# A change to a kernel

A Trainium2 kernel in raw Bass. Each change is traced through the code before it is run; then its result is given, and at the end why.

## The inputs

From the reference program:

~~~python
D_MODEL = 2048
BATCH = 1
SEQ = 512
DEPTH = 1
DEC_BATCH = 1
DEC_SEQ = 32
PAST_LEN = 512
CHUNK = 64
CONV_DIM = D_MODEL // 2
CONV_WIDTH = 31
GLA_HEADS = 4
GLA_DK = D_MODEL // 16
GLA_DV = D_MODEL // 8
GLA_RANK = 16
GLA_TAU = 16.0
QK_DIM = GLA_HEADS * GLA_DK
V_DIM = GLA_HEADS * GLA_DV
IN_COLS = 2 * CONV_DIM + 2 * QK_DIM + 2 * V_DIM + GLA_RANK
PEER_HEADS = 8
PEER_NKEYS = 128
PEER_TOPK = 16
PEER_DKEY = 256
PEER_BLOCK = 128
N_EXPERTS = PEER_NKEYS * PEER_NKEYS
LN_EPS = 1e-5
ALPHA = (2.0 * DEPTH) ** 0.25
BETA = (8.0 * DEPTH) ** -0.25
kernel_name = 'hymba_conformer_gla_peer_stream'
_drawn_inputs = setup_inputs
def setup_inputs(seed: int = 0) -> dict:
    key = jax.random.key(seed)
    ks = jax.random.split(key, 24)
    nrm = lambda i, shape, s: jax.random.normal(ks[i], shape, jnp.float32) * s
    dsc = D_MODEL ** -0.5
    w_in = jnp.concatenate([
        nrm(0, (DEPTH, D_MODEL, CONV_DIM), dsc * BETA),
        nrm(1, (DEPTH, D_MODEL, CONV_DIM), dsc),
        nrm(2, (DEPTH, D_MODEL, 2 * QK_DIM), dsc),
        nrm(3, (DEPTH, D_MODEL, V_DIM), dsc * BETA),
        nrm(4, (DEPTH, D_MODEL, V_DIM + GLA_RANK), dsc),
    ], axis=-1)
    return {
        'x_prompt': nrm(5, (BATCH, SEQ, D_MODEL), 1.0),
        'x_sample': nrm(6, (DEC_BATCH, DEC_SEQ, D_MODEL), 1.0),
        'state_conv': nrm(7, (DEPTH, DEC_BATCH, CONV_WIDTH - 1, CONV_DIM), 0.5),
        'state_gla': nrm(8, (DEPTH, DEC_BATCH, GLA_HEADS, GLA_DK, GLA_DV), 0.5),
        'w_in': w_in,
        'conv_w': nrm(9, (DEPTH, CONV_WIDTH, CONV_DIM), CONV_WIDTH ** -0.5),
        'conv_b': nrm(10, (DEPTH, CONV_DIM), 0.02),
        'conv_ln_g': 1.0 + nrm(11, (DEPTH, CONV_DIM), 0.02),
        'conv_ln_b': nrm(12, (DEPTH, CONV_DIM), 0.02),
        'gla_gate_w': nrm(13, (DEPTH, GLA_RANK, QK_DIM), GLA_RANK ** -0.5),
        'gla_gate_b': 1.0 + nrm(14, (DEPTH, QK_DIM), 0.1),
        'gla_norm_g': 1.0 + nrm(15, (DEPTH, V_DIM), 0.02),
        'w_out': nrm(16, (DEPTH, D_MODEL, D_MODEL), dsc * BETA),
        'ln1_g': 1.0 + nrm(17, (DEPTH, D_MODEL), 0.02),
        'ln1_b': nrm(18, (DEPTH, D_MODEL), 0.02),
        'peer_w_query': nrm(19, (DEPTH, D_MODEL, PEER_HEADS * PEER_DKEY), dsc),
        'peer_sub_keys': nrm(20, (DEPTH, PEER_HEADS, 2, PEER_NKEYS, PEER_DKEY // 2), (PEER_DKEY // 2) ** -0.5),
        'peer_u': nrm(21, (DEPTH, N_EXPERTS, D_MODEL), dsc),
        'peer_v': nrm(22, (DEPTH, N_EXPERTS, D_MODEL), BETA),
        'ln2_g': 1.0 + nrm(23, (DEPTH, D_MODEL), 0.02),
        'ln2_b': jax.random.normal(jax.random.fold_in(key, 99), (DEPTH, D_MODEL), jnp.float32) * 0.02,
    }
def setup_inputs(seed=0):
    import zlib
    import numpy as np
    out = dict(_drawn_inputs(seed))
    spreads = {}
    factors = {'conv_ln_g': 3.089,
     'conv_ln_b': 3.152,
     'gla_norm_g': 3.164,
     'ln2_g': 2.882,
     'ln2_b': 2.846}
    for name, (base, spread) in spreads.items():
        noise = np.random.default_rng([zlib.crc32(name.encode()), seed]).standard_normal(out[name].shape)
        drawn = base * np.exp(spread * noise) if base else spread * noise
        out[name] = __import__('jax').numpy.asarray(drawn.astype(out[name].dtype))
    for name, factor in factors.items():
        out[name] = (out[name] * factor).astype(out[name].dtype)
    return out
~~~

## The kernel

This version passes the check below. Parts that the changes do not touch are left out, as marked.

~~~python
from contextlib import ExitStack
import numpy as np
import concourse.bass as bass
from concourse import mybir
from concourse.alu_op_type import AluOpType as ALU
F32 = mybir.dt.float32
F32R = mybir.dt.float32r
U32 = mybir.dt.uint32
I32 = mybir.dt.int32
ACT = mybir.ActivationFunctionType
AX = mybir.AxisListType.X
P = 128
TP, TS = 512, 32
T = TP + TS
TH = T // 2
D = 2048
KT = D // P
CONV, CW = 1024, 31
CT = CONV // P
NPAD = CW - 1
EXT = NPAD + TP + NPAD + TS
YL = EXT - NPAD
HEADS, DK, DV, RANK = 4, 128, 256, 16
TAU = 16.0
CH = 64
NC = TP // CH
PH, NKEY, TOPK = 8, 128, 16
TT = 5
EG = 8
NG = NKEY // EG
GC = 32
NGC = T // GC
EPS = 1e-5
ALPHA = 2.0 ** 0.25
AHEAD = 2
LEVELS = (32, 16, 8, 4, 2, 1)
class Counts:
    def __init__(self, eng):
        self.eng, self.base, self.loops = eng, {}, []
    def value(self, sem):
        v = self.base.get(sem.name, 0)
        for reg, per in self.loops:
            if per.get(sem.name, 0):
                v = reg * per[sem.name] + v
        return v
    def inc(self, ins, sem):
        ins.then_inc(sem, 1)
        self.base[sem.name] = self.base.get(sem.name, 0) + 1
    def done(self, ins, sem):
        self.inc(ins, sem)
        self.eng.wait_ge(sem, self.value(sem))
    def lag(self, ins, sem):
        self.inc(ins, sem)
        self.eng.wait_ge(sem, self.value(sem) - 1)
    def loop(self, n, per):
        return _Loop(self, n, per)
class _Loop:
    def __init__(self, c, n, per):
        self.c, self.n, self.per = c, n, {s.name: k for s, k in per.items()}
    def __enter__(self):
        self.fori = self.c.eng.Fori(0, self.n)
        reg = self.fori.__enter__()
        self.before = dict(self.c.base)
        self.c.loops.append((reg, self.per))
        return reg
    def __exit__(self, *e):
        self.c.loops.pop()
        if e[0] is None:
            for name in set(self.c.base) | set(self.per):
                got = self.c.base.get(name, 0) - self.before.get(name, 0)
                assert got == self.per.get(name, 0), (name, got, self.per.get(name, 0))
                self.c.base[name] = self.before.get(name, 0) + self.n * got
        return self.fori.__exit__(*e)
def program(nc, xT, w_in, w_f, w_out, w_q, u_t, v_t, conv_state, conv_w, conv_vec, gla_state,
# ... lines 75 to 77 left out
    with ctx:
        lo0 = -(-nc.sbuf_base // 32) * 32
        def at(name, shape, dt, off):
            return nc.alloc_sbuf_tensor_at(name, shape, dt, offset=lo0 + off)
        def sem(name):
            return ctx.enter_context(nc.semaphore(name))
        ROW = T * 4
        X0, X1 = 0, KT * ROW
        M0, M1 = 2 * KT * ROW, 3 * KT * ROW
        R0 = 4 * KT * ROW
        TILE = KT * P * 4
        C0 = R0 + 6 * TILE
# ... lines 90 to 92 left out
        r1 = at("r1", [P, KT, T], F32, X0)
        mh = at("mh", [P, KT, T], F32R, M0)
        ml = at("ml", [P, KT, T], F32R, M1)
        x_raw = at("x_raw", [P, KT, T], F32, M0)
        wraw = at("wraw", [P, 2, KT, P], F32, R0)
        wh = at("wh", [P, 2, KT, P], F32R, R0 + 2 * TILE)
# ... lines 99 to 105 left out
        lvec = at("lvec", [P, 4, KT], F32, C0 + 1696)
        wf_raw = at("wf_raw", [P, KT, RANK], F32, M1)
        z = at("z", [P, 6, T], F32, M0)
        bcum = at("bcum", [P, T], F32, M0 + 6 * ROW)
        keep = at("keep", [P, T], F32, M0 + 7 * ROW)
        state = at("state", [P, NC + 1, DV], F32, M1)
        kdN = at("kdN", [CH, NC + 1, P], F32, M1 + 9216)
        dist0 = at("dist0", [P, T], F32, M1 + 9216 + 4608)
        qe = [at(f"qe{u}", [P, T], F32, M0 + (14 + u) * ROW) for u in range(2)]
        ke = [at(f"ke{u}", [P, T], F32, M1 + (14 + u) * ROW) for u in range(2)]
        masks = at("masks", [CH, 7, CH], F32, S0)
        gw = at("gw", [RANK, HEADS, P], F32, S0 + 1792)
# ... lines 118 to 123 left out
        dist = [dist0, dist1]
        stmp = at("stmp", [CH, NC + 1, CH], F32, M1 + 9216)
        hf = at("hf", [P, CT, T], F32, M1 + CT * ROW)
        E0 = M0 + CT * ROW
        ext = at("ext", [P, 2, EXT], F32, E0)
        csum1 = at("csum1", [P, T], F32, E0 + 2 * EXT * 4)
        csum2 = at("csum2", [P, T], F32, E0 + 2 * EXT * 4 + ROW)
        E1 = E0 + 2 * EXT * 4 + 2 * ROW
        cst = at("cst", [P, CT, NPAD], F32, E1)
        cpo = at("cpo", [P, 2, CT, NPAD], F32, E1 + CT * NPAD * 4)
        assert E1 + 3 * CT * NPAD * 4 <= M0 + 14 * ROW
        yb = [at("yb0", [P, YL], F32, S0 + 6016), at("yb1", [P, YL], F32, S0 + 8320)]
        yfb = at("yfb", [P, 2, T], F32, S0 + 10624)
        csq = at("csq", [P, 2, T], F32, M1 + 14 * ROW)
        yf = at("yf", [P, CT, T], F32, M1)
        sum1 = at("sum1", [P, T], F32, S0 + 9344)
        sum2 = at("sum2", [P, T], F32, S0 + 11520)
        sq = at("sq", [P, T], F32, S0 + 13696)
        tmp = [at(f"tmp{u}", [P, T], F32, S0 + 15872 + u * ROW) for u in range(2)]
        x2t = [at(f"x2t{u}", [P, T], F32, S0 + u * ROW) for u in range(4)]
        SC = 4
        qT = at("qT", [P, 2, T], F32, M0)
        skT = at("skT", [P, 2 * PH, P], F32, M0 + 2 * ROW)
        o = M1
        sc = at("sc", [P, SC, TT, P], F32, o); o += SC * TT * P * 4
        scw = at("scw", [P, TT, P], F32, o); o += TT * P * 4
        cand = at("cand", [P, TT, 256], F32, o); o += TT * 1024
        candw = at("candw", [P, TT, 256], F32, o); o += TT * 1024
        oh = at("oh", [P, TT, 16, 16], F32, o); o += TT * 1024
        sv = at("sv", [P, 2, TT, 16], F32, o); o += 640
        si = at("si", [P, 2, TT, 16], U32, o); o += 640
        sif = at("sif", [P, 2, TT, 16], F32, o); o += 640
        bs = at("bs", [P, TT, 16], F32, o); o += 320
        pos = at("pos", [P, TT, 16], U32, o); o += 320
        pab = at("pab", [P, 2, TT, 16], U32, o); o += 640
        pabf = at("pabf", [P, 2, TT, 16], F32, o); o += 640
        assert o <= M1 + KT * ROW, o - M1
        picks = at("picks", [P, 3, TT, PH, 16], F32, S0)
        gsum = at("gsum", [P, TT * PH], F32, S0 + 7680)
        picksT = at("picksT", [P, 3, T], F32, S0 + 7840)
        gate_h = at("gate_h", [P, T], F32R, S0 + 14368)
        gate_l = at("gate_l", [P, T], F32R, S0 + 14368 + ROW)
        hb = at("hb", [P, 2, 2, T], F32, M0)
        gst = at("gst", [P, P, GC], F32, M0 + 4 * ROW)
        OH = 2 * 4 * P * 4
        oneAh = at("oneAh", [P, 2, 4, P], F32R, M1)
        oneAl = at("oneAl", [P, 2, 4, P], F32R, M1 + OH)
        oneB = at("oneB", [P, 2, 4, P], F32R, M1 + 2 * OH)
        Wh = [at(f"Wh{v}", [P, EG, T], F32R, X0 + v * KT * ROW) for v in range(2)]
        Wl = [at(f"Wl{v}", [P, EG, T], F32R, X0 + v * KT * ROW + EG * ROW) for v in range(2)]
        acc = at("acc", [P, KT, T], F32, M1)
        gt = at("gt", [P, NGC, EG, GC], F32, S0)
        hg = at("hg", [P, EG, T], F32, M0 + 4 * ROW)
        wt = [at(f"wt{v}", [P, T], F32, S0 + EG * ROW + v * ROW) for v in range(2)]
        fsum1 = at("fsum1", [P, T], F32, M0)
        fsum2 = at("fsum2", [P, T], F32, M0 + ROW)
        fsq = [at(f"fsq{u}", [P, T], F32, M0 + (2 + u) * ROW) for u in range(2)]
        ps = ctx.enter_context(nc.psum_tensor("ps", [P, 8, 512], F32))
        x_in = [sem(f"x_in{i}") for i in range(4)]
        consts_in, wf_in, keys_in = sem("consts_in"), sem("wf_in"), sem("sub_keys_in")
        w_in_s = [sem("w_slot0_in"), sem("w_slot1_in")]
        whi, wlo = sem("w_hi_split"), sem("w_lo_split")
        mm = sem("tile_mm_done")
        x_hi, x_lo = sem("x_hi_split"), sem("x_lo_split")
        f_mm, f_out, z_out, ones_set = sem("f_mm"), sem("f_out"), sem("z_out"), sem("ones_set")
        dve, act = sem("dve_step"), sem("act_step")
        gz_mm, soft, gz_ra, gz_rd = sem("gate_mm"), sem("softplus"), sem("gate_read_act"), sem("gate_read_dve")
        vt_mm, vt_out, kt_mm, kt_out = sem("v_turned"), sem("v_out"), sem("k_turned"), sem("k_out")
        dist_s, decay_s, qke, sc_mm, sc_out = (
            sem("distances"), sem("decays"), sem("qk_decayed"), sem("score_mm"), sem("score_out"))
        qb_s, kd_s, p_mm, p_out, o_mm, o_out, rs_mm, head_out = (
            sem("q_from_start"), sem("k_to_end"), sem("kv_mm"), sem("states"), sem("o_mm"), sem("o_out"),
            sem("rms_mm"), sem("head_done"))
        gs_in, st_out = sem("gla_state_in"), sem("gla_state_out")
        cst_in, cst_out = sem("conv_state_in"), sem("conv_state_out")
        sg_s, glu_s, yf_s, csq_s, yf_st, cst_s, cmean_mm, stat_s, ycn_s, ysilu_s, mixh_s, mix_s, mixc_s = (
            sem("gate_sigmoid"), sem("glu_done"), sem("conv_done"), sem("conv_square"), sem("conv_stored"),
            sem("conv_sums"), sem("conv_mean_mm"), sem("conv_stats_moved"), sem("conv_normed"),
            sem("conv_silu"), sem("mix_hi"), sem("head_mix_ready"),
            sem("conv_mix_ready"))
        yf_in = [sem("conv_back0"), sem("conv_back1")]
        r_s, rsq_s, rsq_u, rst_s, rmean_mm, x2n_s, x2a_s, x2h_s, x2_s, sc_set = (
            sem("residual_ready"), sem("residual_square"), sem("residual_square_used"), sem("norm1_sums"),
            sem("norm1_mean_mm"), sem("x2_normed"), sem("x2_scaled"), sem("x2_hi"), sem("x2_ready"),
            sem("score_pad_set"))
        inv_s, root_s = sem("inverse_variance"), sem("inverse_deviation")
        q_out, s_mm, s_out, topk_s, gd_s, ge_s, picks_s, pt_mm, pt_out = (
            sem("q_out"), sem("key_scores"), sem("key_scores_out"), sem("head_picked"), sem("gate_diff"),
            sem("gate_exp"), sem("picks_ready"), sem("picks_turned"), sem("picks_turned_out"))
        oneh, g_mm, g_out = sem("one_hots"), sem("g_mm"), sem("g_out")
        g_st, h_st = sem("g_stored"), [sem("h_stored0"), sem("h_stored1")]
        g_in, h_in = sem("g_group_in"), sem("h_group_in")
        h_out, w_s, y_add, acc_set = sem("gelu_out"), sem("w_ready"), sem("y_added"), sem("acc_set")
        wp_s, wh_s = sem("w_product"), sem("w_hi")
        n2_sq, n2_used, n2_st, n2_mm, n2_dve, n2_pool, n2_out, y_st = (
            sem("norm2_square"), sem("norm2_square_used"), sem("norm2_sums"), sem("norm2_mean_mm"),
            sem("norm2_by_dve"), sem("norm2_by_pool"), sem("norm2_out"), sem("y_stored"))
        POOL_K = range(2, KT, 3)
        NZ, NCV, NO, NQ = 6 * HEADS, 2 * CT, KT, 2 * PH
        A_OUT, A_Q, A_U = NZ + NCV, NZ + NCV + NO, NZ + NCV + NO + NQ
        BLK = 10
        assert BLK * HEADS == A_OUT and 2 * HEADS == CT
        A_V = A_U + NKEY
        U_A, U_B = 4, NGC
        U_C = NKEY // 4 - U_A - U_B
        halves = [slice(h * TH, (h + 1) * TH) for h in range(2)]
        e_state, e_sample = NPAD + TP, NPAD + TP + NPAD
        def n_conv(c):
            return BLK * (c // 2) + 2 * (c % 2)
        def n_head(h, j):
            return BLK * h + 4 + j
        chunks = [(c, c * CH, CH) for c in range(NC)] + [(NC, TP, TS)]
        def parts(a):
            return a.rearrange("p (h t) -> p h t", h=2)
        def zr(u):
            return ps[:, 2 * u:2 * u + 2, 0:TH]
        def yr(u):
            return ps[:, 4 + 2 * u:6 + 2 * u, 0:TH]
        def f(ap):
            return ap.bitcast(F32)
        block = ctx.enter_context(nc.Block())
        @block.sync
        def _(sp):
            def load(dst, src, s):
                sp.dma_start(dst, src).then_inc(s, 16)
            def tile(src, u):
                load(wraw[:, u], src, w_in_s[u])
            def pairs(w):
                return w.rearrange("(n u) p k c -> n u p k c", u=2)
# ... lines 253 to 261 left out
            def stream(src, n0, i0, i1):
                s = pairs(src)
                with sp.Fori(0, i1 - i0) as i:
                    for u in range(2):
                        sp.wait_ge(wlo, i * 2 + (n0 + u - 1))
                        tile(s[bass.ds(i + i0, 1), u].rearrange("o p k c -> (o p) k c"), u)
            stream(w_in, 2, 1, (NZ + NCV) // 2)
            stream(w_out, A_OUT, 0, NO // 2)
            s = pairs(w_q)
            for u in range(2):
                sp.wait_ge(wlo, A_Q + u - 1)
                tile(s[0, u], u)
            sp.wait_ge(mm, A_Q)
            load(skT[:], sub_keys, keys_in)
            stream(w_q, A_Q + 2, 1, NQ // 2)
            stream(u_t, A_U, 0, NKEY // 2)
            gsrc = g_dram.rearrange("c j (g e) t -> g j c (e t)", e=EG)
            hsrc = h_dram.rearrange("(g n) p u t -> g p n (u t)", n=EG // 2)
            vs = v_t.rearrange("(g n u) p k c -> g n u p k c", u=2, n=EG // 2)
            def group_in(g):
                for dst, src, q in ((gt[:].rearrange("p c e t -> p c (e t)"), gsrc, g_in),
                                    (hg[:].rearrange("p (n u) t -> p n (u t)", u=2), hsrc, h_in)):
                    a = src[g] if isinstance(g, int) else src[bass.ds(g, 1)].rearrange("o p n q -> (o p) n q")
                    load(dst, a, q)
            def v_pairs(g, i0, i1):
                with sp.Fori(i0, i1) as i:
                    for u in range(2):
                        sp.wait_ge(wlo, (g * EG + (A_V - 1 + u)) + i * 2)
                        t = vs[bass.ds(g, 1), bass.ds(i, 1), u]
                        tile(t.rearrange("o q p k c -> (o q p) k c"), u)
            sp.wait_ge(g_st, 16 * NGC)
            for v in range(2):
                sp.wait_ge(h_st[v], 16 * (EG // 4))
            group_in(0)
            with sp.Fori(0, NG - 1) as g:
                v_pairs(g, 0, EG // 4)
                sp.wait_ge(w_s, g * EG + EG)
                for v in range(2):
                    sp.wait_ge(h_st[v], 16 * (NKEY // 4))
                group_in(g + 1)
                v_pairs(g, EG // 4, EG // 2)
            with sp.Fori(NG - 1, NG) as g:
                v_pairs(g, 0, EG // 2)
            for k in range(0, KT, 2):
                sp.wait_ge(n2_out, k + 2)
                sp.dma_start(y_out[:, k:k + 2], acc[:, k:k + 2]).then_inc(y_st, 16)
            sp.wait_ge(y_st, 16 * (KT // 2))
        @block.gpsimd
        def _(pool):
            nc.gpsimd.memset(ones[:], 1.0).then_inc(ones_set, 1)
            def lo(n, u, freed):
                pool.wait_ge(whi, n + 1)
                if freed is not None:
                    pool.wait_ge(mm, freed)
                nc.gpsimd.tensor_tensor(wl[:, u], wraw[:, u], f(wh[:, u]), ALU.subtract).then_inc(wlo, 1)
            for u in range(2):
                lo(u, u, None)
            def lo_pairs(i0, i1):
                with pool.Fori(i0, i1) as i:
                    for u in range(2):
                        lo(i * 2 + u, u, i * 2 + (u - 1))
# ... lines 323 to 330 left out
            lo_pairs(A_Q // 2 + 1, A_V // 2 + 1)
            with pool.Fori(1, NKEY // 2) as i:
                for u in range(2):
                    lo(i * 2 + (A_V + u), u, i * 4 + (A_V + 2 * u - 2))
# ... lines 335 to 340 left out
        def _(pe):
            mat = nc.tensor.matmul
            def job(u, n, ah, al, out, waits, first_k=None, ks=range(KT), begin=True, end=True):
                if begin:
                    pe.wait_ge(wlo, n + 1)
                    for s, v in waits:
                        pe.wait_ge(s, v)
                for k in ks:
                    if first_k:
                        first_k(k)
                    for w, m in ((wh, ah), (wh, al), (wl, ah)):
                        for h in range(2):
                            ins = mat(out[:, h], w[:, u, k], m[:, k, halves[h]],
                                      start=(begin and k == ks[0] and w is wh and m is ah),
                                      stop=(end and k == ks[-1] and w is wl))
                if end:
                    ins.then_inc(mm, 1)
            pe.sem_inc(g_mm, AHEAD)
            pe.wait_ge(wf_in, 16)
            for k in range(KT):
# ... lines 361 to 366 left out
            def mean_mm(s1, s2, b, wait, value, done):
                pe.wait_ge(wait, value)
                for j, s in enumerate((s1, s2)):
                    for i in range(2):
                        ins = mat(ps[:, b + 2 * j + i, 0:TH], ones[:], s[:, halves[i]], start=True, stop=True)
                ins.then_inc(done, 1)
            def conv_waits(c, gate):
                if c % 2:
                    return [(sg_s if gate else glu_s, c)]
                return [(z_out, 3 * c if gate else 3 * c - 1)] if c else []
            def conv_piece(h, i):
                if h + 1 == HEADS:
                    return
                c, gate, q = 2 * h + 2 + i // 8, i // 4 % 2, i % 4
                job(gate, n_conv(c) + gate, xh, xl, zr(gate), conv_waits(c, gate),
                    ks=range(4 * q, 4 * q + 4), begin=(q == 0), end=(q == 3))
            def gla(h):
# ... lines 384 to 386 left out
                for i in range(2):
                    ins = mat(ps[:, 4 + i, 0:TH], gw[:, h], flr[:, halves[i]], start=True, stop=True)
                ins.then_inc(gz_mm, 1)
                if h == HEADS - 1:
# ... lines 391 to 442 left out
                pe.wait_ge(p_out, 2 * h + 1)
                mat(ps[:, 4, 0:DV], kdN[0:TS, NC], vN[0:TS, NC], start=True, stop=True).then_inc(p_mm, 1)
                conv_piece(h, 12)
                pe.wait_ge(qb_s, h + 1)
# ... lines 447 to 473 left out
            def w_out_k(k):
                if k >= CT:
                    pe.wait_ge(mix_s, 1 + (k >= 12))
                else:
                    pe.wait_ge(mixc_s, k + 1)
            for u in range(2):
                job(u, A_OUT + u, mh, ml, zr(u), [(stat_s, 1)], w_out_k, ks=range(CT, KT), end=False)
            for k in range(CT):
                for u in range(2):
                    job(u, A_OUT + u, mh, ml, zr(u), [], w_out_k, ks=range(k, k + 1), begin=False, end=(k == CT - 1))
            with pe.Fori(1, NO // 2) as i:
                for u in range(2):
                    job(u, i * 2 + (A_OUT + u), mh, ml, zr(u), [(r_s, i * 2 + (u - 1))])
            mean_mm(sum1, sum2, 4, rst_s, 1, rmean_mm)
            def x2_k(k):
                pe.wait_ge(x2_s, k + 1)
            def q_job(u, n):
                job(u, n + A_Q, xh, xl, zr(u), [(q_out, n - 1)])
            def key_scores(u, n):
                pe.wait_ge(q_out, n + 1)
                if not (isinstance(n, int) and n < 2):
                    pe.wait_ge(s_out, n - 1)
                for tt in range(TT):
                    m = P if tt < 4 else TS
                    o_ps = ps[0:m, 4 + 2 * u, tt * P:tt * P + P] if tt < 4 else ps[0:m, 5 + 2 * u, 0:P]
                    key = skT[:, n] if isinstance(n, int) else skT[:, bass.ds(n, 1)].rearrange("p o c -> p (o c)")
                    ins = mat(o_ps, qT[:, u, tt * P:tt * P + m], key, start=True, stop=True)
                ins.then_inc(s_mm, 1)
            for k in range(KT):
# ... lines 503 to 506 left out
            key_scores(0, 0)
            with pe.Fori(1, NQ // 2) as i:
                q_job(0, i * 2)
                key_scores(1, i * 2 - 1)
# ... lines 511 to 513 left out
            def u_tile(n, u):
                job(u, n + A_U, xh, xl, zr(u), [(h_out, n + 1)])
            def g_group(q, v, bank):
                pe.wait_ge(oneh, q + 1)
                pe.wait_ge(g_out, q + 1)
                for t in range(4):
                    o_ps = ps[:, bank, t * P:(t + 1) * P]
                    mat(o_ps, oneB[:, v, t], oneAh[:, v, t], start=True, stop=False)
                    ins = mat(o_ps, oneB[:, v, t], oneAl[:, v, t], start=False, stop=True)
                ins.then_inc(g_mm, 1)
            pe.wait_ge(q_out, NQ)
            with pe.Fori(0, U_A) as i:
                for w in range(4):
                    u_tile(i * 4 + w, w % 2)
# ... lines 528 to 537 left out
            pe.wait_ge(pt_out, 1)
            with pe.Fori(0, U_B) as i:
                for w in range(4):
                    u_tile(i * 4 + (4 * U_A + w), w % 2)
                    for q in range(2):
                        g_group(i * 8 + (2 * w + q), q, 4 + (2 * w + q) % 4)
            with pe.Fori(0, U_C) as i:
                for w in range(4):
                    u_tile(i * 4 + (4 * (U_A + U_B) + w), w % 2)
            def v_products(v, u, d, e):
                for w, m in ((wh, Wh[v]), (wh, Wl[v]), (wl, Wh[v])):
                    for h in range(2):
                        ins = mat(yr(d)[:, h], w[:, u, d * EG + e], m[:, e, halves[h]],
                                  start=(e == 0 and w is wh and m is Wh[v]), stop=(e == EG - 1 and w is wl))
                return ins
            def v_tile(g, v, i, u):
                pe.wait_ge(wlo, (g * EG + (A_V + u + 1)) + i * 2)
                pe.wait_ge(w_s, g * EG + EG)
                for d in range(2):
                    pe.wait_ge(y_add, g * KT + (i * 4 + (2 * u + d + 1)))
                    for e in range(EG):
                        ins = v_products(v, u, d, e)
                    ins.then_inc(mm, 1)
            def v_group(g, v, i0=0):
                with pe.Fori(i0, EG // 2) as i:
                    for u in range(2):
                        v_tile(g, v, i, u)
# ... lines 565 to 570 left out
                    ins = v_products(0, 0, d, e)
                    if e == EG - 1:
                        ins.then_inc(mm, 1)
            v_tile(0, 0, 0, 1)
            v_group(0, 0, 1)
            v_group(1, 1)
            with pe.Fori(1, NG // 2) as g:
                for v in range(2):
                    v_group(g * 2 + v, v)
            mean_mm(fsum1, fsum2, 4, n2_st, 1, n2_mm)
        @block.scalar
        def _(a):
            C = Counts(a)
            go = nc.scalar.activation
            def hi(n, u, freed):
                a.wait_ge(w_in_s[u], n * 8 + (16 - 8 * u))
                if freed is not None:
                    a.wait_ge(mm, freed)
                go(wh[:, u], wraw[:, u], ACT.Copy).then_inc(whi, 1)
            a.sem_inc(g_out, 4)
            a.sem_inc(h_out, AHEAD)
            for i in range(4):
                a.wait_ge(x_in[i], 16)
                go(xh[:, 4 * i:4 * i + 4], x_raw[:, 4 * i:4 * i + 4], ACT.Copy).then_inc(x_hi, 1)
            hi(0, 0, None)
            hi(1, 1, None)
            a.wait_ge(f_mm, 1)
            go(parts(flr[:]), ps[0:RANK, 4:6, 0:TH], ACT.Copy).then_inc(f_out, 1)
            a.wait_ge(consts_in, 16 * 9)
            def root(buf, n):
                a.wait_ge(inv_s, n + 1)
                go(buf[:], buf[:], ACT.Sqrt).then_inc(root_s, 1)
            def gla_state_in(h):
                a.dma_start(state[:, 0], gla_state[:, h]).then_inc(gs_in, 16)
            gla_state_in(0)
            a.wait_ge(x_lo, 4)
            a.dma_start(cst[:], conv_state).then_inc(cst_in, 16)
            def conv_value(c):
                n = n_conv(c)
                a.wait_ge(mm, n + 1)
                hi(n + 2, 0, None)
            def conv_gate(c):
                n, e = n_conv(c) + 1, c % 2
                a.wait_ge(mm, n + 1)
                if c >= 2:
                    a.wait_ge(yf_s, c - 1)
                go(ext[:, e, NPAD:NPAD + TH], ps[:, 2, 0:TH], ACT.Sigmoid)
                go(ext[:, e, NPAD + TH:e_state], ps[:, 3, 0:TP - TH], ACT.Sigmoid)
                go(ext[:, e, e_sample:EXT], ps[:, 3, TP - TH:TH], ACT.Sigmoid).then_inc(sg_s, 1)
                hi(n + 2, 1, None)
            def conv_square(c):
                a.wait_ge(yf_s, c + 1)
                a.dma_start(yf_dram[c], yfb[:, c % 2]).then_inc(yf_st, 16)
                go(csq[:, c % 2], yfb[:, c % 2], ACT.Square).then_inc(csq_s, 1)
# ... lines 625 to 627 left out
            def gla(h):
                nxt = 2 * h + 2 if h + 1 < HEADS else None
                a.wait_ge(gz_mm, h + 1)
                C.done(go(parts(qe[0][:]), yr(0), ACT.Abs, bias=gb[:, h:h + 1]), gz_ra)
# ... lines 632 to 669 left out
                ins.then_inc(o_out, 1)
                if not nxt:
                    a.wait_ge(st_out, 32 * HEADS)
                    for i in range(2):
# ... lines 674 to 699 left out
            for c in range(CT + 1):
# ... lines 701 to 704 left out
                if c:
                    a.wait_ge(ysilu_s, c)
                    go(mh[:, c - 1], yf[:, c - 1], ACT.Copy).then_inc(mixh_s, 1)
            with C.loop(NO // 2, {}) as i:
                for u in range(2):
                    n = i * 2 + u
                    a.wait_ge(mm, n + (A_OUT + 1))
                    hi(n + (A_OUT + 2), u, None)
                    a.wait_ge(r_s, n + 1)
                    a.wait_ge(rsq_u, n + 1)
# ... lines 715 to 725 left out
            def q_evict(u, n, hi_next):
                a.wait_ge(mm, n + (A_Q + 1))
                if not (isinstance(n, int) and n < 2):
                    a.wait_ge(s_mm, n - 1)
                go(parts(qT[:, u]), zr(u), ACT.Copy).then_inc(q_out, 1)
                if hi_next:
                    hi(n + (A_Q + 2), u, None)
            def score_evict(n, slot, first=False):
                a.wait_ge(s_mm, n + 1)
                if not first:
                    a.wait_ge(topk_s, n - (SC - 1))
                go(sc[:, slot, 0:4].rearrange("p q k -> p (q k)"), ps[:, 4 + 2 * (slot % 2), :], ACT.Copy)
                go(sc[0:TS, slot, 4], ps[0:TS, 5 + 2 * (slot % 2), 0:P], ACT.Copy).then_inc(s_out, 1)
            for n in range(SC):
                q_evict(n % 2, n, True)
                if n:
                    score_evict(n - 1, n - 1, True)
            with a.Fori(1, NQ // SC) as i:
                for j in range(SC):
                    q_evict(j % 2, i * SC + j, True)
                    score_evict(i * SC + (j - 1), (j - 1) % SC)
            score_evict(NQ - 1, SC - 1)
            def u_tile(n, w, first):
                a.wait_ge(mm, n + (A_U + 1))
                if w % 2 == 0 and not first:
                    a.wait_ge(h_st[w // 2], (n - w) * 4)
                C.done(go(parts(hb[:, w // 2, w % 2]), zr(w % 2), ACT.Gelu), h_out)
                hi(n + (A_U + 2), w % 2, None)
            def h_store(i, w):
                d = h_dram[bass.ds(i * 2 + w // 2, 1)] if not isinstance(i, int) else h_dram[2 * i + w // 2:2 * i + w // 2 + 1]
                a.dma_start(d.rearrange("o p u t -> (o p) u t"), hb[:, w // 2]).then_inc(h_st[w // 2], 16)
            def u_four(i, first=False):
                for w in range(4):
                    u_tile(i * 4 + w, w, first)
                    if w % 2:
                        h_store(i, w)
            C.base[h_out.name] = AHEAD
            u_four(0, True)
            with C.loop(U_A - 2, {h_out: 4}) as i:
                u_four(i + 1)
            a.wait_ge(gd_s, 1)
            go(picks[:, 0], picks[:, 0], ACT.Exp).then_inc(ge_s, 1)
            u_four(U_A - 1)
            a.wait_ge(pt_mm, 1)
            for j in range(3):
                go(picksT[:, j, 0:TP], ps[:, 4 + j, :], ACT.Copy)
            go(picksT[:, :, TP:T], ps[:, 7, 0:3 * TS].rearrange("p (a t) -> p a t", a=3), ACT.Copy).then_inc(pt_out, 1)
            def g_evict(c, q, first):
                a.wait_ge(g_mm, c * 8 + (q + 1 + AHEAD))
                if q == 0 and not first:
                    a.wait_ge(g_st, c * 16)
                C.done(go(gst[:, :, 4 * q:4 * q + 4].rearrange("p i t -> p t i"),
                          ps[:, 4 + q % 4, :].rearrange("p (t i) -> p t i", t=4), ACT.Copy), g_out)
            def u_and_g(c, first=False):
                for w in range(4):
                    u_tile((c + U_A) * 4 + w, w, False)
                    if w % 2:
                        h_store(c + U_A, w)
                    for q in range(2):
                        g_evict(c, 2 * w + q, first)
                d = g_dram[bass.ds(c, 1)].rearrange("o j i t -> (o j) i t") if not isinstance(c, int) else g_dram[c]
                a.dma_start(d, gst[:]).then_inc(g_st, 16)
            C.base[g_out.name] = 4
            u_and_g(0, True)
            with C.loop(U_B - 1, {h_out: 4, g_out: 8}) as i:
                u_and_g(i + 1)
            with C.loop(U_C, {h_out: 4}) as i:
                u_four(i + (U_A + U_B))
            for e in range(EG):
                a.wait_ge(wp_s, e + 1)
                go(Wh[0][:, e], wt[e % 2][:], ACT.Copy).then_inc(wh_s, 1)
            with a.Fori(0, (NG - 1) * EG // 2) as i:
                for u in range(2):
                    hi(i * 2 + (A_V + u + 2), u, i * 4 + (A_V + 2 * u + 2))
            for m in range(EG):
                n = (NG - 1) * EG + m
                if m + 2 < EG:
                    hi(A_V + n + 2, m % 2, A_V + 2 * n + 2)
                for k in (2 * m, 2 * m + 1):
                    a.wait_ge(y_add, AHEAD + (NG - 1) * KT + k + 1)
                    if k >= 2:
                        a.wait_ge(n2_used, k - 1)
                    go(fsq[k % 2][:], acc[:, k], ACT.Square).then_inc(n2_sq, 1)
            root(fsum2, HEADS + 2)
            for k in range(KT):
                if k in POOL_K:
                    a.wait_ge(n2_pool, 2 * POOL_K.index(k) + 2)
                else:
                    a.wait_ge(n2_dve, k + 1 - len([j for j in POOL_K if j < k]))
                go(acc[:, k], acc[:, k], ACT.Identity, scale=lvec[:, 2, k:k + 1],
                   bias=lvec[:, 3, k:k + 1]).then_inc(n2_out, 1)
            a.wait_ge(y_st, 16 * (KT // 2))
            a.wait_ge(st_out, 32 * HEADS)
            a.wait_ge(cst_out, 32)
            a.wait_ge(g_st, 16 * NGC)
            for v in range(2):
                a.wait_ge(h_st[v], 16 * (NKEY // 4))
        @block.vector
        def _(v_):
            C = Counts(v_)
            tt_, ts_, stt_, cp = (nc.vector.tensor_tensor, nc.vector.tensor_scalar,
                                  nc.vector.scalar_tensor_tensor, nc.vector.tensor_copy)
            def one(ap):
                return ap.rearrange("p o t -> p (o t)")
            v_.sem_inc(y_add, AHEAD)
            C.base[y_add.name] = AHEAD
            v_.sem_inc(rsq_u, 1)
            C.base[rsq_u.name] = 1
            for i in range(4):
                s = slice(4 * i, 4 * i + 4)
                v_.wait_ge(x_hi, i + 1)
                C.inc(tt_(xl[:, s], x_raw[:, s], f(xh[:, s]), ALU.subtract), x_lo)
            v_.wait_ge(x_lo, 4)
            v_.wait_ge(f_mm, 1)
            C.done(nc.vector.memset(keep[:], 1.0), dve)
            nc.vector.memset(keep[:, 0:TP:CH], 0.0)
# ... lines 842 to 844 left out
            def blocks(ap, l):
                m = LEVELS[l]
                n = (TP if m == CH // 2 else T) // (2 * m)
                return ap[:, 0:n * 2 * m].rearrange("p (n two m) -> p n two m", two=2, m=m), n, m
            def gla(h):
# ... lines 850 to 855 left out
                if h == HEADS - 1:
                    v_.sem_inc(cst_s, 1)
                v_.wait_ge(soft, h + 1)
                C.done(tt_(ke[0][:], bcum[:], qe[0][:], ALU.subtract), dve)
                C.done(nc.vector.tensor_tensor_scan(bcum[:], keep[:], ke[0][:], 0.0, ALU.mult, ALU.add), dve)
                def distances(l):
                    b, n, m = blocks(bcum, l)
                    d, _, _ = blocks(dist[l % 2], l)
                    mid = b[:, :, 0, m - 1:m].to_broadcast([P, n, m])
                    tt_(d[:, :, 0], mid, b[:, :, 0], ALU.subtract)
                    C.done(tt_(d[:, :, 1], b[:, :, 1], mid, ALU.subtract), dist_s)
# ... lines 867 to 931 left out
            def glu(c):
                e = c % 2
                v_.wait_ge(mm, n_conv(c) + 1)
                v_.wait_ge(sg_s, c + 1)
                for r, src in ((slice(NPAD, NPAD + TH), ps[:, 0, 0:TH]),
                               (slice(NPAD + TH, e_state), ps[:, 1, 0:TP - TH])):
                    tt_(ext[:, e, r], src, ext[:, e, r], ALU.mult)
                r = slice(e_sample, EXT)
                C.done(tt_(ext[:, e, r], ps[:, 1, TP - TH:TH], ext[:, e, r], ALU.mult), glu_s)
# ... lines 941 to 959 left out
            def norm_stats(n, s1, s2, t, sums):
                C.done(ts_(parts(s1[:]), sums(0), 1.0 / n, None, ALU.mult), dve)
                C.done(tt_(t[:], s1[:], s1[:], ALU.mult), dve)
                C.done(stt_(parts(s2[:]), sums(1), 1.0 / n, parts(t[:]), ALU.mult, ALU.subtract), dve)
                C.done(ts_(s2[:], s2[:], 0.0, EPS, ALU.max, ALU.add), dve)
                C.done(nc.vector.reciprocal(s2[:], s2[:]), inv_s)
                v_.wait_ge(root_s, C.base[inv_s.name])
# ... lines 967 to 992 left out
            C.done(nc.vector.memset(sum2[:], 0.0), dve)
            with C.loop(NO // 2, {dve: 4, r_s: 2, rsq_u: 2}) as i:
                for u in range(2):
                    n = bass.ds(i * 2 + u, 1)
# ... lines 997 to 1001 left out
                    C.done(tt_(sum2[:], sum2[:], sq[:], ALU.add), rsq_u)
            v_.sem_inc(rst_s, 1)
            C.done(nc.vector.memset(sc[:], 0.0), sc_set)
            v_.wait_ge(rmean_mm, 1)
# ... lines 1006 to 1014 left out
            LOWEST = -3.0e38
# ... lines 1016 to 1029 left out
            for h in range(PH):
# ... lines 1031 to 1038 left out
                cp(picks[:, 0, :, h], bs[:])
                ts_(pab[:, 0], pos[:], 4, None, ALU.logical_shift_right)
                C.done(ts_(pab[:, 1], pos[:], 15, None, ALU.bitwise_and), dve)
                C.done(cp(pabf[:], pab[:]), dve)
                flat = [P, TT * 16, 16]
# ... lines 1044 to 1049 left out
            g2 = picks[:, 0].rearrange("p t h k -> p (t h) k")
            C.done(cp(gsum[:], g2[:, :, 0]), dve)
            gs_b = gsum[:].unsqueeze(2).to_broadcast([P, TT * PH, 16])
            C.done(tt_(g2, g2, gs_b, ALU.subtract), gd_s)
            v_.wait_ge(ge_s, 1)
            C.done(nc.vector.tensor_reduce(gsum[:], g2, AX, ALU.add), dve)
            C.done(nc.vector.reciprocal(gsum[:], gsum[:]), dve)
            C.done(tt_(g2, g2, gs_b, ALU.mult), picks_s)
            v_.wait_ge(pt_out, 1)
            C.done(cp(gate_h[:], picksT[:, 0]), dve)
            C.done(tt_(gate_l[:], picksT[:, 0], f(gate_h[:]), ALU.subtract), dve)
            with C.loop(T // 8, {oneh: 2}) as i:
                for u in range(2):
                    v_.wait_ge(g_mm, i * 2 + (u + 1))
                    for t in range(4):
                        tok = bass.ds(i * 8 + (4 * u + t), 1)
                        ts_(oneAh[:, u, t], iota[:], picksT[:, 1, tok], f(gate_h[:, tok]), ALU.is_equal, ALU.mult)
                        ts_(oneAl[:, u, t], iota[:], picksT[:, 1, tok], f(gate_l[:, tok]), ALU.is_equal, ALU.mult)
                        ins = ts_(oneB[:, u, t], iota[:], picksT[:, 2, tok], None, ALU.is_equal)
                    C.inc(ins, oneh)
            v_.wait_ge(g_mm, T // 4 + AHEAD)
            with C.loop(KT, {dve: 2}) as k:
                kk = bass.ds(k, 1)
                C.done(ts_(one(acc[:, kk]), one(f(xh[:, kk])), ALPHA, None, ALU.mult), dve)
                C.done(stt_(one(acc[:, kk]), one(f(xl[:, kk])), ALPHA, one(acc[:, kk]), ALU.mult, ALU.add), dve)
            v_.sem_inc(acc_set, 1)
            def make_w(g, v, es):
                for j, e in enumerate(es):
                    v_.wait_ge(g_in, g * 16 + 16)
                    v_.wait_ge(h_in, g * 16 + 16)
                    gate = gt[:, :, e].rearrange("p c o t -> p c (o t)")
                    hh = one(hg[:, e]).rearrange("p (c t) -> p c t", c=NGC)
                    C.lag(tt_(wt[j][:].rearrange("p (c t) -> p c t", c=NGC), hh, gate, ALU.mult), dve)
                for j, e in enumerate(es):
                    C.lag(cp(one(Wh[v][:, e]), wt[j][:]), dve)
                v_.wait_ge(dve, C.value(dve))
                for j, e in enumerate(es):
                    C.inc(tt_(one(Wl[v][:, e]), wt[j][:], one(f(Wh[v][:, e])), ALU.subtract), w_s)
                v_.wait_ge(w_s, C.value(w_s))
            def add_y(g, i, u):
                for d in range(2):
                    v_.wait_ge(mm, (g * KT + (A_V + 2 * u + d + 1)) + i * 4)
                    dd = bass.ds(i * 4 + (2 * u + d), 1)
                    a_ = parts(one(acc[:, dd]))
                    C.done(tt_(a_, a_, yr(d), ALU.add), y_add)
# ... lines 1095 to 1097 left out
            def w_lo(e):
                v_.wait_ge(wh_s, e + 1)
                C.inc(tt_(Wl[0][:, e], wt[e % 2][:], f(Wh[0][:, e]), ALU.subtract), w_s)
            for e in range(EG):
                if e >= 2:
                    v_.wait_ge(w_s, e - 1)
                C.inc(tt_(wt[e % 2][:].rearrange("p (c t) -> p c t", c=NGC),
                          hg[:, e].rearrange("p (c t) -> p c t", c=NGC), gt[:, :, e], ALU.mult), wp_s)
                if e:
                    w_lo(e - 1)
            w_lo(EG - 1)
            v_.wait_ge(w_s, EG)
            def v_group(g, v):
                with C.loop(EG // 4, {y_add: 4}) as i:
                    for u in range(2):
                        add_y(g, i, u)
                with C.loop(EG // 4, {y_add: 4, dve: 8, w_s: 4}) as i:
                    for u in range(2):
                        make_w(g + 1, 1 - v, [bass.ds(i * 4 + (2 * u + j), 1) for j in range(2)])
                        add_y(g, i + EG // 4, u)
            with C.loop(NG // 2 - 1, {y_add: 2 * KT, dve: 32, w_s: 2 * EG}) as g:
                for v in range(2):
                    v_group(g * 2 + v, v)
# ... lines 1121 to 1123 left out
            for k in range(KT):
# ... lines 1125 to 1129 left out
                C.done(tt_(fsum2[:], fsum2[:], fsq[k % 2][:], ALU.add), n2_used)
            v_.sem_inc(n2_st, 1)
            v_.wait_ge(n2_mm, 1)
            norm_stats(D, fsum1, fsum2, fsq[0], yr)
            for k in range(KT):
                if k not in POOL_K:
                    C.done(tt_(acc[:, k], acc[:, k], fsum1[:], ALU.subtract), dve)
                    C.inc(tt_(acc[:, k], acc[:, k], fsum2[:], ALU.mult), n2_dve)
def _tiles(w, cols):
    n = w.shape[1] // cols
    return np.ascontiguousarray(w.reshape(-1, P, n, cols).transpose(2, 1, 0, 3))
def _by_feature(a):
    return np.ascontiguousarray(a.T.reshape(-1, P, a.shape[0]).transpose(1, 0, 2))
def _level_masks():
    s, t = np.arange(CH)[:, None], np.arange(CH)[None, :]
    m = [((s // l) % 2 == 0) & (t // l == s // l + 1) for l in LEVELS] + [s == t]
    return np.ascontiguousarray(np.stack(m, 1).astype(np.float32))
def kernel(x_prompt, x_sample, state_conv, state_gla, w_in, conv_w, conv_b, conv_ln_g, conv_ln_b,
           gla_gate_w, gla_gate_b, gla_norm_g, w_out, ln1_g, ln1_b, peer_w_query, peer_sub_keys,
           peer_u, peer_v, ln2_g, ln2_b):
    import concourse.bacc as bacc
    from concourse.bass_utils import run_bass_kernel_spmd
    w_in = np.asarray(w_in)[0]
    QK, V = HEADS * DK, HEADS * DV
# ... lines 1154 to 1161 left out
    def vec(a):
        return np.asarray(a)[0].reshape(-1, P).T
# ... lines 1164 to 1189 left out
    args = [nc.dram_tensor("in_" + n, a.shape, F32, kind="ExternalInput").ap() for n, a in ins.items()]
    args += [nc.dram_tensor("out_" + n, s, F32, kind="ExternalOutput").ap() for n, s in outs.items()]
    args.append(nc.dram_tensor("g_scratch", (NGC, P, P, GC), F32, kind="Internal").ap())
    args.append(nc.dram_tensor("h_scratch", (NKEY // 2, P, 2, T), F32, kind="Internal").ap())
    args.append(nc.dram_tensor("conv_scratch", (CT, P, T), F32, kind="Internal").ap())
# ... lines 1195 to 1197 left out
    def rows(a):
        return np.ascontiguousarray(np.asarray(a).transpose(2, 1, 0).reshape(1, 1, NPAD, CONV))
    def states(a):
        return np.ascontiguousarray(np.asarray(a).transpose(1, 0, 2))[None, None]
# ... lines 1202 to 1204 left out
~~~

## The check

Each version is built for the chip and then run in the instruction-level simulator with its race detector on. The run must end, and the outputs must be finite and agree with the reference within bounds. A version can fail by a data race, a semaphore race, a deadlock, NaN or inf, wrong values, a read of memory that it has not written, or a refusal by the build. The simulator fills memory that was never written with NaN and refuses most reads of bytes that still belong to an earlier tile.

## Change 1, to the kernel above

~~~diff
--- before.py
+++ after.py
@@ -164,8 +164,8 @@
         gate_h = at("gate_h", [P, T], F32R, S0 + 14368)
         gate_l = at("gate_l", [P, T], F32R, S0 + 14368 + ROW)
         hb = at("hb", [P, 2, 2, T], F32, M0)
-        gst = at("gst", [P, P, GC], F32, M0 + 4 * ROW)
         OH = 2 * 4 * P * 4
+        gst = [at("gst0", [P, P, GC], F32, M0 + 4 * ROW), at("gst1", [P, P, GC], F32, M1 + 3 * OH)]
         oneAh = at("oneAh", [P, 2, 4, P], F32R, M1)
         oneAl = at("oneAl", [P, 2, 4, P], F32R, M1 + OH)
         oneB = at("oneB", [P, 2, 4, P], F32R, M1 + 2 * OH)
@@ -211,7 +211,7 @@
             sem("q_out"), sem("key_scores"), sem("key_scores_out"), sem("head_picked"), sem("gate_diff"),
             sem("gate_exp"), sem("picks_ready"), sem("picks_turned"), sem("picks_turned_out"))
         oneh, g_mm, g_out = sem("one_hots"), sem("g_mm"), sem("g_out")
-        g_st, h_st = sem("g_stored"), [sem("h_stored0"), sem("h_stored1")]
+        g_st, h_st = [sem("g_stored0"), sem("g_stored1")], [sem("h_stored0"), sem("h_stored1")]
         g_in, h_in = sem("g_group_in"), sem("h_group_in")
         h_out, w_s, y_add, acc_set = sem("gelu_out"), sem("w_ready"), sem("y_added"), sem("acc_set")
         wp_s, wh_s = sem("w_product"), sem("w_hi")
@@ -289,7 +289,8 @@
                         sp.wait_ge(wlo, (g * EG + (A_V - 1 + u)) + i * 2)
                         t = vs[bass.ds(g, 1), bass.ds(i, 1), u]
                         tile(t.rearrange("o q p k c -> (o q p) k c"), u)
-            sp.wait_ge(g_st, 16 * NGC)
+            for v in range(2):
+                sp.wait_ge(g_st[v], 16 * (NGC // 2 + 1))
             for v in range(2):
                 sp.wait_ge(h_st[v], 16 * (EG // 4))
             group_in(0)
@@ -589,6 +590,7 @@
                 go(wh[:, u], wraw[:, u], ACT.Copy).then_inc(whi, 1)
             a.sem_inc(g_out, 4)
             a.sem_inc(h_out, AHEAD)
+            a.sem_inc(g_st[1], 16)
             for i in range(4):
                 a.wait_ge(x_in[i], 16)
                 go(xh[:, 4 * i:4 * i + 4], x_raw[:, 4 * i:4 * i + 4], ACT.Copy).then_inc(x_hi, 1)
@@ -770,25 +772,27 @@
             for j in range(3):
                 go(picksT[:, j, 0:TP], ps[:, 4 + j, :], ACT.Copy)
             go(picksT[:, :, TP:T], ps[:, 7, 0:3 * TS].rearrange("p (a t) -> p a t", a=3), ACT.Copy).then_inc(pt_out, 1)
-            def g_evict(c, q, first):
+            def g_evict(c, b, q, stored):
                 a.wait_ge(g_mm, c * 8 + (q + 1 + AHEAD))
-                if q == 0 and not first:
-                    a.wait_ge(g_st, c * 16)
-                C.done(go(gst[:, :, 4 * q:4 * q + 4].rearrange("p i t -> p t i"),
+                if q == 0 and stored is not None:
+                    a.wait_ge(g_st[b], stored)
+                C.done(go(gst[b][:, :, 4 * q:4 * q + 4].rearrange("p i t -> p t i"),
                           ps[:, 4 + q % 4, :].rearrange("p (t i) -> p t i", t=4), ACT.Copy), g_out)
-            def u_and_g(c, first=False):
+            def u_and_g(c, b, stored=None):
                 for w in range(4):
                     u_tile((c + U_A) * 4 + w, w, False)
                     if w % 2:
                         h_store(c + U_A, w)
                     for q in range(2):
-                        g_evict(c, 2 * w + q, first)
+                        g_evict(c, b, 2 * w + q, stored)
                 d = g_dram[bass.ds(c, 1)].rearrange("o j i t -> (o j) i t") if not isinstance(c, int) else g_dram[c]
-                a.dma_start(d, gst[:]).then_inc(g_st, 16)
+                a.dma_start(d, gst[b][:]).then_inc(g_st[b], 16)
             C.base[g_out.name] = 4
-            u_and_g(0, True)
-            with C.loop(U_B - 1, {h_out: 4, g_out: 8}) as i:
-                u_and_g(i + 1)
+            u_and_g(0, 0)
+            assert U_B % 2 == 1
+            with C.loop(U_B // 2, {h_out: 8, g_out: 16}) as i:
+                for b in (1, 0):
+                    u_and_g(i * 2 + (2 - b), b, i * 16 + 16)
             with C.loop(U_C, {h_out: 4}) as i:
                 u_four(i + (U_A + U_B))
             for e in range(EG):
@@ -817,7 +821,8 @@
             a.wait_ge(y_st, 16 * (KT // 2))
             a.wait_ge(st_out, 32 * HEADS)
             a.wait_ge(cst_out, 32)
-            a.wait_ge(g_st, 16 * NGC)
+            for v in range(2):
+                a.wait_ge(g_st[v], 16 * (NGC // 2 + 1))
             for v in range(2):
                 a.wait_ge(h_st[v], 16 * (NKEY // 4))
         @block.vector
@@ -1068,6 +1073,7 @@
                         ins = ts_(oneB[:, u, t], iota[:], picksT[:, 2, tok], None, ALU.is_equal)
                     C.inc(ins, oneh)
             v_.wait_ge(g_mm, T // 4 + AHEAD)
+            v_.wait_ge(g_st[1], 16 * (NGC // 2 + 1))
             with C.loop(KT, {dve: 2}) as k:
                 kk = bass.ds(k, 1)
                 C.done(ts_(one(acc[:, kk]), one(f(xh[:, kk])), ALPHA, None, ALU.mult), dve)
~~~

### Trace

1. The diff, in order.
   - `gst` becomes a list: gst0 at `M0 + 4 * ROW` as before, gst1 at `M1 + 3 * OH`.
   - `g_st` becomes two semaphores.
   - SP waits for both at `16 * (NGC // 2 + 1)` before `group_in(0)`.
   - ACT pre-increments `g_st[1]` by 16.
   - `g_evict`/`u_and_g` take a buffer index `b` and a value `stored`; the loop has `U_B // 2` trips of two groups.
   - ACT's closing wait covers both semaphores.
   - DVE waits for `g_st[1]` before it writes `acc`.

2. Sizes and place. T = 544, ROW = 2176, GC = 32, NGC = 17. A `gst` buffer takes 128 * 32 * 4 = 16384 bytes per partition. OH = 2 * 4 * 128 * 4 = 4096, so gst1 spans M1 + 12288 to M1 + 28672. The M1 region holds 16 * 2176 = 34816 bytes, so gst1 stays inside. `oneAh`, `oneAl` and `oneB` end at M1 + 12288, exactly where gst1 begins; they do not overlap. No total grows.

3. Older tenants of those bytes. From M1: `sc` ends at 10240, `scw` at 12800, `cand` at 17920, `candw` at 23040, `oh` at 28160, `sv` at 28800. So gst1 overlays the tail of `scw`, all of `cand`, `candw` and `oh`, and most of `sv`. Can ACT write gst1 while DVE still uses them? The first write is in group c = 1. Before it, ACT has executed `a.wait_ge(ge...)`-side work and `a.wait_ge(pt_mm, 1)`, and `g_evict` waits for `g_mm` at 8 + 0 + 1 + 2 = 11.

4. One correction to step 3: ACT waits for `gd_s`, not `ge_s`; ACT is the one that raises `ge_s`. The order holds through `g_mm`. The 11th count is AHEAD = 2 plus nine PE groups, and the ninth group waits `pe.wait_ge(oneh, q + 1)` with q = 8, so at 9. DVE raises `oneh` only after the picking, after `C.done(..., picks_s)` and after `pt_out`. The helper top16 is left out, but the picking precedes these waits on DVE's own queue, and the printed picking steps end in `C.done`. ACT's own writes to `sc` lie below 10240. The overlay is ordered by `g_mm`, as far as the printed lines show.

5. The next tenant: `acc` covers all of M1, written by DVE from `C.loop(KT, {dve: 2})`. `v_.wait_ge(g_mm, T // 4 + AHEAD)` orders the one-hot reads of PE only; it says nothing about ACT's evictions into gst1 or the DMA reads out of it. The added `v_.wait_ge(g_st[1], 16 * (NGC // 2 + 1))` does. Its value is 16 * 9 = 144. Odd groups are 1, 3, ..., 15: eight stores, 128, plus the pre-increment of 16, so 144. This value requires every store from gst1 in full, and each store follows its evictions. The reuse is closed.

6. The count for gst0: even groups 0, 2, ..., 16 are nine stores, 144, with no pre-increment. SP's two waits at 144 therefore cover all 17 stores to `g_dram`, and also the release of gst0's bytes, which `hg` at `M0 + 4 * ROW` takes over. ACT's last wait has the same numbers. The old 16 * 17 = 272 splits correctly, since 144 + 144 = 272 + 16.

7. The loop by hand. `u_and_g(0, 0)` has `stored=None` and does not wait. U_B // 2 = 8 trips, with c = 2i + 1 on b = 1 and c = 2i + 2 on b = 0.
   - i = 0: c = 1 waits `g_st[1]` >= 16, met by the pre-increment; c = 2 waits `g_st[0]` >= 16, the store of c = 0.
   - i = 3: c = 7 waits `g_st[1]` >= 64, which is 16 plus stores 1, 3, 5; c = 8 waits `g_st[0]` >= 64, which is stores 0, 2, 4, 6.
   - i = 7: c = 15 waits >= 128, which is 16 plus seven stores; c = 16 waits >= 128, which is stores 0 to 14, eight of them.
   
   From c = 2 on, every wait names exactly the last store out of the buffer it is about to overwrite.

8. Could partial increments of two DMAs fill one count? The Trainium skill's DMA page warns that two DMAs in flight on one semaphore can pass an intermediate wait, and asks for one semaphore per slot. Here a store from buffer b is issued only after ACT's wait for the prior store of the same b. At most one is in flight per semaphore, while c = 1 and c = 2 use different ones. No semaphore race here.

9. The pre-increment. `a.sem_inc(g_st[1], 16)` stands near the start of ACT's queue, far ahead of the first store on that semaphore. The same DMA page says a DMA semaphore should be dedicated and be 0 at first DMA use; here it holds 16. Does this alter any wait? Each wait is still met by one definite set of increments, all multiples of 16, and the increment precedes its waits in ACT's queue. The printed code mixes `sem_inc` only with engine semaphores (`g_out`, `rsq_u`), so whether a builder check objects is not shown. This stays as residual risk, without a printed line that fails.

10. Counters of `Counts`. A trip makes eight `u_tile` calls and 16 evictions: {h_out: 8, g_out: 16} matches the assertion. `g_out` starts at base 4, is 12 after group 0, and 12 + 8 * 16 = 140 at the end. For PE, the last group q = 135 waits `g_out` >= 136, met by the evictions before it. `h_out` gains 64 over the loop, as 16 trips of 4 did.

11. Indices. `(c + U_A) * 4 + w` at c = 2i + 1 is 8i + 20 + w; at c = 16 it gives 80 to 83, and `u_four(0 + 21)` follows with 84. `h_store(c + U_A, w)` writes rows 2(c + 4) and 2(c + 4) + 1, and `(n - w) * 4` gives 16(c + 4), the count of earlier stores per half. `g_mm` at c = 16, q = 7 asks for 128 + 8 + 2 = 138, the final value.

12. Store after eviction: each `g_evict` ends in `C.done`, whose wait covers completion, so `a.dma_start(d, gst[b][:])` reads finished bytes. Eight evictions q = 0 to 7 fill all 32 columns, so nothing unwritten is read. Operands are unchanged in shape, PSUM to SBUF by ACT.

13. Deadlock through DVE's new wait? In groups 0 to 16 ACT needs from DVE only `oneh`, through PE, all 136 of which precede that wait. PE, Pool and SP in groups 0 to 16 do not need `acc_set`. SP's wait at 144 depends on ACT alone. No cycle.

14. The riskiest new access is ACT's eviction into gst1 over the top-k scratch and under the later `acc`. The first side is closed by `g_mm` through `oneh`, the second by DVE's wait at 144. The remaining doubts are the nonzero DMA semaphore and the omitted picking lines. The forecast is a pass.

Verdict before the run: it passes the check (chance of passing: 80 in 100).

### Result

The version passed the check.

## Why change 1 passed

A near version failed with a data race:

~~~text
RaceCondition: Single-core race (core 0)
WRITE(acc_134) without proper synchronization with prior op READ(gst1_126) that updates g_stored1 to 144, but this WRITE only waited on g_stored1 >= 128. The prior op is SDMA packets on HWDGE queue of Activation (qActDynamicHW) engines 0,1,2,3,4,5,6,7,8,9,10,11,12,13,14,15 (#80 on engine 0).
[cut]
~~~

From that version to this one:

~~~diff
--- before.py
+++ after.py
@@ -1074,4 +1074,5 @@
                     C.inc(ins, oneh)
             v_.wait_ge(g_mm, T // 4 + AHEAD)
+            v_.wait_ge(g_st[1], 16 * (NGC // 2 + 1))
             with C.loop(KT, {dve: 2}) as k:
                 kk = bass.ds(k, 1)
~~~

`acc` starts at `M1` and takes 34816 bytes per partition; `gst1` lies inside it, at `M1` + 12288 to `M1` + 28672. DVE overwrites those bytes in `C.loop(KT, {dve: 2})`, while ACT's queue has issued DMAs that read them.

The older wait, `v_.wait_ge(g_mm, T // 4 + AHEAD)`, requires 138, so PE's last one-hot group is done. That group waits for `g_out` >= 136, which puts ACT inside group 16. By then ACT has passed only the wait of group 15, `g_st[1]` >= 128: the pre-increment of 16 plus seven stores. The store of group 15 itself, the eighth, may still be reading `gst1`, because group 16 uses `gst0` and waits on `g_st[0]`.

The added `v_.wait_ge(g_st[1], 16 * (NGC // 2 + 1))` asks for 144, so all eight stores have landed. The near version lacks only this line, and its message names that pair: READ(gst1_126), which raises `g_stored1` to 144, against WRITE(acc_134), which waited only for 128.

The deciding rule comes from the DMA skill page and the message: before an engine's compute overwrites bytes that a DMA issued by ACT reads, a full semaphore count that covers that DMA must have arrived. For `g_st[1]`, raised by ACT's DMAs, this pass in the simulator says nothing about the page's advice that a DMA semaphore be 0 at first DMA use.

The trace in hindsight. The forecast was right. Step 5 decided it: it found that `g_mm` does not cover the DMA reads of `gst1` and that 144 does. One clause of step 5 is false: that `g_mm` says nothing about ACT's evictions into `gst1`. PE's last group waits for `g_out` >= 136, the pre-increment of 4 plus 132 evictions, so all eight evictions of group 15 are done by then; only the DMA read of its store is left open. Step 3's "`a.wait_ge(ge...)`-side work" is also wrong, as ACT waits for `gd_s`, but step 4 withdraws it.

Step 4 leans on left-out picking lines for the earlier tenants of `gst1`; the pass supports that order in the simulator. Step 9's doubt about the `sem_inc` of 16 is settled for the checker, which accepted it; a chip was not run.

To carry over. When a second staging buffer is laid over bytes that a later tensor takes, check that the later writer waits for the last DMA out of that buffer in full, since the issuing engine's own reuse waits stop one store short.
